# A change to a kernel

A Trainium2 kernel in raw Bass. Each change is traced through the code before it is run; then its result is given, and at the end why.

## The inputs

From the reference program:

~~~python
D_MODEL = 2048
BATCH = 1
SEQ = 256
DEPTH = 1
DEC_BATCH = 8
DEC_SEQ = 4
PAST_LEN = 2048
PAGE_SIZE = 128
HG_HEADS = 16
HG_KDIM = 128
HG_VDIM = D_MODEL // HG_HEADS
HG_CHUNK = 64
ML_HEADS = 8
ML_VDIM = D_MODEL // ML_HEADS
ML_QKDIM = ML_VDIM // 2
ML_CHUNK = 64
D_FF = ((8 * D_MODEL // 3 + 255) // 256) * 256
CONV_W = 3
EPS = 1e-6
HG_KW = HG_HEADS * HG_KDIM
HG_VW = HG_HEADS * HG_VDIM
ML_QKW = ML_HEADS * ML_QKDIM
ML_VW = ML_HEADS * ML_VDIM
IN_SPLITS = (HG_KW, HG_KW, HG_VW, HG_VW, ML_QKW, ML_QKW, ML_VW, ML_HEADS, ML_HEADS, ML_VW, D_MODEL, D_MODEL)
D_IN = sum(IN_SPLITS)
kernel_name = 'hgrn2_mlstm_convffn_adaln_step'
_drawn_inputs = setup_inputs
def setup_inputs(seed: int = 0) -> dict:
    key = jax.random.key(seed)
    ks = jax.random.split(key, 24)
    nrm = lambda k, shape, s: jax.random.normal(k, shape, jnp.float32) * s
    D = D_MODEL
    return {
        'x_prompt': nrm(ks[0], (BATCH, SEQ, D), 1.0),
        'x_sample': nrm(ks[1], (DEC_BATCH, DEC_SEQ, D), 1.0),
        'c_prompt': nrm(ks[2], (BATCH, D), 1.0),
        'c_sample': nrm(ks[3], (DEC_BATCH, D), 1.0),
        'state_hgrn': nrm(ks[4], (DEPTH, DEC_BATCH, HG_HEADS, HG_KDIM, HG_VDIM), 0.5),
        'state_mlstm_C': nrm(ks[5], (DEPTH, DEC_BATCH, ML_HEADS, ML_QKDIM, ML_VDIM), 0.5),
        'state_mlstm_n': nrm(ks[6], (DEPTH, DEC_BATCH, ML_HEADS, ML_QKDIM), 0.5),
        'state_mlstm_m': nrm(ks[7], (DEPTH, DEC_BATCH, ML_HEADS), 1.0),
        'state_conv': nrm(ks[8], (DEPTH, DEC_BATCH, CONV_W - 1, D_FF), 1.0),
        'ada_w': nrm(ks[9], (DEPTH, D, 6 * D), 0.5 * D ** -0.5),
        'ada_b': nrm(ks[10], (DEPTH, 6 * D), 0.02),
        'w_in': nrm(ks[11], (DEPTH, D, D_IN), D ** -0.5),
        'hg_lb_logits': nrm(ks[12], (DEPTH + 1, HG_KW), 0.1),
        'hg_norm_w': 1.0 + nrm(ks[13], (DEPTH, HG_VW), 0.02),
        'ml_i_bias': nrm(ks[14], (DEPTH, ML_HEADS), 0.1),
        'ml_f_bias': jnp.linspace(3.0, 6.0, ML_HEADS, dtype=jnp.float32)[None, :] + nrm(ks[15], (DEPTH, ML_HEADS), 0.1),
        'ml_norm_w': 1.0 + nrm(ks[16], (DEPTH, ML_VW), 0.02),
        'w_out': nrm(ks[17], (DEPTH, D, D), D ** -0.5),
        'conv_w': nrm(ks[18], (DEPTH, CONV_W, D_FF), CONV_W ** -0.5),
        'conv_b': nrm(ks[19], (DEPTH, D_FF), 0.02),
        'w_up': nrm(ks[20], (DEPTH, D, 2 * D_FF), D ** -0.5),
        'w_down': nrm(ks[21], (DEPTH, D_FF, D), D_FF ** -0.5),
        'final_norm_w': 1.0 + nrm(ks[22], (D,), 0.02),
    }
def setup_inputs(seed=0):
    import zlib
    import numpy as np
    out = dict(_drawn_inputs(seed))
    spreads = {}
    factors = {'hg_norm_w': 8.0, 'ml_norm_w': 8.0, 'conv_b': 8.0, 'final_norm_w': 2.829}
    for name, (base, spread) in spreads.items():
        noise = np.random.default_rng([zlib.crc32(name.encode()), seed]).standard_normal(out[name].shape)
        drawn = base * np.exp(spread * noise) if base else spread * noise
        out[name] = __import__('jax').numpy.asarray(drawn.astype(out[name].dtype))
    for name, factor in factors.items():
        out[name] = (out[name] * factor).astype(out[name].dtype)
    return out
~~~

## The kernel

This version passes the check below. Parts that the changes do not touch are left out, as marked.

~~~python
from contextlib import ExitStack
import numpy as np
import concourse.bass as bass
from concourse import mybir
F32 = mybir.dt.float32
F32R = mybir.dt.float32r
I32 = mybir.dt.int32
ALU = mybir.AluOpType
ACT = mybir.ActivationFunctionType
P = 128
D = 2048
KT = D // P
TP = 256
NS = 8
LS = 4
TS = NS * LS
T = TP + TS
NB = 1 + NS
EPS = 1e-6
HH = 16
MH = 8
# ... lines 22 to 25 left out
SUB = 32
NSUB = TP // SUB
HSC = float(P) ** -0.5
# ... lines 29 to 31 left out
CONST_ALL = 31
FREE = 1
LEAD = 3
RING = 4
KC = 4
CN = 256
# ... lines 38 to 44 stand in the diff
N_ADA1 = (0, 0)
# ... lines 46 to 52 stand in the diff
    return base[0] + i * chunks, base[1] + i * pairs
def hg_base(i):
    return ahead(N_HG, i, HG_STEP, len(HG_BLOCKS) // 2)
def ml_base(i):
    return ahead(N_ML, i, ML_STEP, len(ML_BLOCKS) // 2)
def ada1_base(i):
    return ahead(N_ADA1, i, 8, 1)
def ada2_base(i):
    return ahead(N_ADA2, i, 8, 1)
def out_base(i):
    return ahead(N_OUT, i, 8, 1)
def up_base(i):
# ... lines 65 to 70 stand in the diff
ML_NSTEP = 12
def steps_at(k, first, chunks, nsteps, heads):
    return [(j, o) for j in range(heads) for o in range(nsteps)
            if first + (j * nsteps + o) * (chunks - first) // (heads * nsteps) == k]
def build(nc, x_prompt, x_sample, c_prompt, c_sample, state_hgrn, state_mlstm_C, state_mlstm_n, state_mlstm_m,
# ... lines 76 to 78 left out
    xT_spill = nc.dram_tensor("xT_spill", (P, KT * T), F32).ap()
    x1_spill = nc.dram_tensor("x1_spill", (P, KT * T), F32).ap()
    with ExitStack() as ctx:
        def sb(name, shape, dt=F32, stack=ctx):
            return stack.enter_context(nc.sbuf_tensor(name, shape, dt))
        def sem(name):
            return ctx.enter_context(nc.semaphore(name))
# ... lines 86 to 110 left out
        merged = sb("merged", [P, KT, T], stack=mixer)
# ... lines 112 to 120 left out
        bmask = sb("bmask", [TS, NS], stack=mixer)
# ... lines 122 to 128 left out
        xT = sb("xT", [P, KT, T], stack=setup)
# ... lines 130 to 140 left out
        hg_mem = ExitStack()
        S = sb("S", [P, 5, 4, T], stack=hg_mem)
        W = sb("W", [P, 5, 4, T], stack=hg_mem)
# ... lines 144 to 153 left out
        qs = sb("qs", [P, TP], stack=hg_mem)
        PT = sb("PT", [P, 2, P], stack=hg_mem)
        PTs = sb("PTs", [TS, TS], stack=hg_mem)
        Vt = sb("Vt", [P, 2, P], stack=hg_mem)
# ... lines 158 to 164 stand in the diff
        hg_mem.close()
        ml_mem = ExitStack()
        mS = sb("mS", [P, 5 * 4, T], stack=ml_mem)
        mW = sb("mW", [P, 12, T], stack=ml_mem)
# ... lines 169 to 210 left out
        R = ctx.enter_context(nc.psum_tensor("R", [P, 4, 512], F32))
# ... lines 212 to 215 left out
        used = sem("used")
        ada_rows = sem("ada_rows")
        ada_cols = sem("ada_cols")
        bank_free = [sem("bank_free0"), sem("bank_free1")]
        ld_c, ld_x, ld_par, ld_conv, ld_gw, ld_gs = (sem(n) for n in ("ld_c", "ld_x", "ld_par", "ld_conv", "ld_gw", "ld_gs"))
        const = sem("const")
        par_t, par_c = sem("par_t"), sem("par_c")
        c_silu, c_t, c_c, c_hi, c_lo = (sem(n) for n in ("c_silu", "c_t", "c_c", "c_hi", "c_lo"))
        cv_t, cv_c = sem("cv_t"), sem("cv_c")
# ... lines 225 to 240 stand in the diff
        ff_conv, ff_gelu, ff_y, ff_hi, ff_lo = (sem(n) for n in ("ff_conv", "ff_gelu", "ff_y", "ff_hi", "ff_lo"))
        tl_t, tl_c = sem("tl_t"), sem("tl_c")
        x2_m, x2_a, x2_sq, x2_acc = (sem(n) for n in ("x2_m", "x2_a", "x2_sq", "x2_acc"))
        y_w, y_t, y_c = sem("y_w"), sem("y_t"), sem("y_c")
        zab = sem("zab")
        ada_v = ada_w[0].rearrange("(kt p) n -> p kt n", p=P)
        win_v = w_in[0].rearrange("(kt p) n -> p kt n", p=P)
# ... lines 248 to 250 left out
        def known(eng, x):
            if not isinstance(x, int):
                eng.compute_val(x)
            return x
        def mid(a, n):
            return a.rearrange("p (a m) -> p a m", a=1).to_broadcast([a.shape[0], n, a.shape[1]])
        def rep_last(a, n):
            return a.rearrange("p (m a) -> p m a", a=1).to_broadcast([a.shape[0], a.shape[1], n])
# ... lines 259 to 264 left out
        def hg_cols(i):
# ... lines 266 to 275 stand in the diff
        def _(sp):
            def block256(N, b, view, col, chunks=4, first=False):
                for s in range(chunks):
                    k = chunks * b + s
                    if not first or k >= RING:
                        sp.wait_ge(lo_done, N[0] + k - 3)
                    sp.dma_start(raw[:, k % RING], view[:, KC * s:KC * (s + 1), bass.ds(col, CN)]).then_inc(landed[k % RING], 16)
            def pair(N, view, col, first=False):
# ... lines 284 to 298 stand in the diff
            with sp.Fori(0, 4) as i:
# ... lines 300 to 307 stand in the diff
                for u in range(2):
                    block256(up_base(i), u, up_v, FF * u + CN * i)
            with sp.Fori(0, 2) as i:
                for u in range(4):
                    block256(down_base(i), u, down_v, 1024 * i + CN * u, chunks=11)
            for tt in range(3):
                sp.wait_ge(y_c, 4 * (tt + 1))
                if tt < 2:
                    sp.dma_start(y_prompt[0, P * tt:P * (tt + 1), :], ytm[:, tt, :]).then_inc(st_y, 16)
# ... lines 317 to 329 stand in the diff
            mm = nc.tensor.matmul
            def tr(out, in_):
                return nc.tensor.transpose(out, in_, ident[0:in_.shape[0], 0:in_.shape[0]])
            def chunk(c, k, first, last, bank, hi, lo, kt0):
# ... lines 334 to 356 left out
            def stream(N, kinds, A0, hook=None):
                for b, kind in enumerate(kinds):
                    pe.wait_ge(bank_free[b % 2], N[1] + b // 2 + FREE)
                    for s in range(4):
                        k = 4 * b + s
                        if kind == "s":
                            chunk(N[0] + k, k, s == 0, s == 3, b % 2, xh, xl, KC * s)
                        else:
                            ada_chunk(N[0] + k, k, s == 0, s == 3, b % 2, KC * s)
                        if s == 1 and b and kinds[b - 1] == "a":
                            ada_turn(A0 + ada_before(b - 1, kinds), (b - 1) % 2)
                        if hook is not None:
                            hook(k)
                if kinds[-1] == "a":
                    ada_turn(A0 + ada_before(len(kinds) - 1, kinds), (len(kinds) - 1) % 2)
# ... lines 372 to 412 left out
            for g in range(2):
                for kt in range(KT):
                    pe.wait_ge(xlo, kt // KC + 1)
                    cols = slice(MH * g, MH * (g + 1))
                    o = R[0:MH, g, 0:T]
                    mm(o, gwh[:, kt, cols], xh[:, kt, :], start=kt == 0, stop=False)
# ... lines 419 to 425 stand in the diff
                    for t in range(2):
# ... lines 427 to 432 stand in the diff
                            pe.wait_ge(hg["y"], n + FREE)
                        for t in range(2):
# ... lines 435 to 444 stand in the diff
                    pe.wait_ge(hg["s0"], 16 * (n + 1))
                    for t in range(2):
                        mm(R[:, 2, P * t:P * (t + 1)], Vt[:, t, :], PT[:, t, :], start=t == 0, stop=False, skip_group_check=True)
                    for c in range(1, NSUB):
                        mm(R[:, 2, SUB * c:SUB * (c + 1)], Sst[:, c - 1, :], qs[:, SUB * c:SUB * (c + 1)], start=False, stop=False, skip_group_check=True)
                    mm(R[:, 2, TP:T], Vts[:, :], PTs[:, :], start=False, stop=False, skip_group_check=True)
# ... lines 451 to 456 stand in the diff
                if o == 8:
                    pe.wait_ge(hg["sq"], n + 1)
                    mm(R[:, 3, 0:T], ones[:, :], lf[:, :], start=True, stop=True).then_inc(hg["ms"], 1)
            def ml_step(j, o, n, i):
                q, k = mW[:, j, :], mW[:, 2 + j, :]
                if o == 1:
                    pe.wait_ge(ml["lr"], n + 1)
                    pe.wait_ge(ml["c2"], n + FREE)
# ... lines 465 to 471 stand in the diff
                    for t in range(2):
                        tr(R[:, 3, P * t:P * (t + 1)], k[:, P * t:P * (t + 1)])
                    tr(R[0:TS, 3, TP:TP + P], k[:, TP:T]).then_inc(ml["kT"], 1)
                if o == 4:
                    pe.wait_ge(ml["k"], 3 * (n + 1))
                    pe.wait_ge(ml["pre"], 2 * (i + 1))
# ... lines 478 to 485 left out
                if o == 6:
# ... lines 487 to 490 left out
                    for v in range(3):
                        bank = 1 + v
# ... lines 493 to 503 left out
                if o == 8:
# ... lines 505 to 515 left out
                    for u in range(2):
                        x = mm(R[:, 2 + u, :], mK[0:TS, 2, :], mVx[:, 2 * u:2 * u + 2, :].rearrange("p a b -> p (a b)"), start=True, stop=True)
                    x.then_inc(ml["st1"], 1)
                if o == 10:
                    pe.wait_ge(ml["c"], 4 * (n + 1) + FREE)
# ... lines 521 to 527 stand in the diff
                for t in range(3):
                    w = P if t < 2 else TS
                    x = tr(R[0:w, 0, 32 * g + MH * t:32 * g + MH * (t + 1)], merged[0:MH, 8 + 5 * g, P * t:P * t + w])
            x.then_inc(row_t, 1)
            pe.wait_ge(row_c, 6)
# ... lines 533 to 554 stand in the diff
            pe.wait_ge(xlo, 8)
            with pe.Fori(0, 4) as i:
                stream(out_base(i), "ss", 0)
            pe.wait_ge(x1_acc, 4 + FREE)
# ... lines 559 to 600 left out
        def _(act):
# ... lines 602 to 704 left out
            def stream(N, kinds, dst, hook):
                for b, kind in enumerate(kinds):
                    for s in range(4):
                        k = 4 * b + s
                        hi(N, k + LEAD)
                        if s == 3:
                            act.wait_ge(used, N[0] + k + 1 + FREE)
                            if kind == "s":
                                A(dst(b - ada_before(b, kinds)), ps[:, b % 2, :, 0:T], ACT.Copy).then_inc(bank_free[b % 2], 1)
                            else:
                                ada_rows_of(b % 2)
# ... lines 716 to 723 stand in the diff
                if k == 0:
# ... lines 725 to 735 stand in the diff
                    act.wait_ge(hg["sig"], 4 * (i + 1))
                    A(lf[:, :], W[:, 1, j, :], ACT.Ln, bias=onec[:, 0:1], scale=lbc[:, 0, bass.ds(h, 1)]).then_inc(hg["logf"], 1)
                if o == 1:
                    act.wait_ge(hg["bm"], 2 * (n + 1))
                    act.wait_ge(hg["out"], n + FREE)
                    A(e1[:, :], bm[:, :], ACT.Exp).then_inc(hg["exp"], 1)
                    A(e2[:, :], bm[:, :], ACT.Exp, scale=-1.0).then_inc(hg["exp"], 1)
                    A(er[:, :], seq(bc[:, 0:TP], SUB)[:, :, SUB // 2 - 1], ACT.Exp).then_inc(hg["exp"], 1)
                if o == 3:
                    act.wait_ge(hg["tr"], 2 * (n + 1))
                    A(Vt[:, :, :], R[:, 1, 0:TP].rearrange("p (a b) -> p a b", a=2), ACT.Copy).then_inc(hg["tok"], 1)
                    A(Vts[:, :], R[0:TS, 1, TP:TP + P], ACT.Copy).then_inc(hg["tok"], 1)
                    A(Kt[:, :, :], R[:, 2, 0:TP].rearrange("p (a b) -> p a b", a=2), ACT.Copy).then_inc(hg["tok"], 1)
                    A(Kts[:, :], R[0:TS, 2, TP:TP + P], ACT.Copy).then_inc(hg["tok"], 1)
                if o == 7:
                    act.wait_ge(hg["o"], n + 1)
                    A(lf[:, :], R[:, 2, 0:T], ACT.Square).then_inc(hg["sq"], 1)
                if o == 8:
                    act.wait_ge(hg["ms"], n + 1)
                    A(bc[:, :], R[:, 3, 0:T], ACT.Ln, bias=epsc[:, 0:1], scale=1.0 / P).then_inc(hg["rstd"], 1)
                    act.wait_ge(hg["rstd"], 2 * n + 1 + FREE)
                    A(e2[:, :], bc[:, :], ACT.Exp, scale=-0.5).then_inc(hg["rstd"], 1)
            def ml_block(i):
                def dst(u):
                    if i is not None:
                        act.wait_ge(ml["pre"], 2 * (i + 1))
                    return mS[:, 2 * u:2 * u + 2, :]
                return dst
            def ml_prologue(k, i):
                if k == 0:
# ... lines 766 to 776 stand in the diff
                    act.wait_ge(ml["kT"], n + 1)
                    for t in range(3):
                        w = P if t < 2 else TS
                        A(mK[0:w, t, :], R[0:w, 3, P * t:P * (t + 1)], ACT.Copy, scale=wkcol[0:w, t, bass.ds(h, 1)]).then_inc(ml["k"], 1)
# ... lines 781 to 797 left out
                if o == 9:
                    act.wait_ge(ml["ms"], n + 1)
# ... lines 800 to 806 stand in the diff
                for t in range(3):
                    w = P if t < 2 else TS
                    A(dst[0:w, t, :], R[0:w, 0, 32 * g + MH * t:32 * g + MH * (t + 1)], ACT.Copy).then_inc(row_c, 1)
            with act.Fori(0, 3) as i:
                def hook(k):
# ... lines 812 to 814 left out
                stream(hg_base(i + 1), HG_BLOCKS, hg_block(i), hook)
            def hook(k):
                hg_prologue(k, 3)
# ... lines 818 to 824 stand in the diff
            with act.Fori(0, 2) as i:
                def hook(k):
# ... lines 827 to 830 left out
            def hook(k):
# ... lines 832 to 834 left out
            stream(ml_base(3), ML_BLOCKS, ml_block(2), hook)
            def hook(k):
# ... lines 837 to 843 stand in the diff
            act.wait_ge(used, N_ADA2[0] + FREE)
            for g in range(4):
                A(xh[:, 4 * g:4 * g + 4, :], merged[:, 4 * g:4 * g + 4, :], ACT.Copy).then_inc(xhi, 1)
# ... lines 847 to 895 left out
        def _(dve):
# ... lines 897 to 927 left out
            def stream(N, kinds, A0, hook):
                for b, kind in enumerate(kinds):
                    for s in range(4):
                        k = 4 * b + s
                        lo(N, k + LEAD)
                        if s == 1 and b and kinds[b - 1] == "a":
                            n = A0 + ada_before(b - 1, kinds)
                            ada_block(n, (b - 1) % 2, 2 * n)
                        hook(k)
                if kinds[-1] == "a":
                    n = A0 + ada_before(len(kinds) - 1, kinds)
                    ada_block(n, (len(kinds) - 1) % 2, 2 * n)
# ... lines 940 to 989 left out
            def hg_step(j, o, n, i):
                h = n
                if o == 0:
# ... lines 993 to 996 left out
                    v = seq(bc[:, 0:TP], SUB)
                    TT(seq(bm[:, 0:TP], SUB), v, v[:, :, SUB // 2 - 1:SUB // 2].to_broadcast([P, NSUB, SUB]), ALU.subtract).then_inc(hg["bm"], 1)
# ... lines 999 to 1005 stand in the diff
                    count = known(dve, n + 1)
                    dve.wait_ge(const, CONST_ALL)
                    dve.wait_ge(hg["scores"], count)
                    nc.vector.copy_predicated(PT[:, :, :], mid(hmask[:, :], 2), R[:, 0, 0:TP].rearrange("p (a b) -> p a b", a=2)).then_inc(hg["pt"], 1)
                    nc.vector.copy_predicated(PTs[:, :], hmask_s[:, :], R[0:TS, 0, TP:T]).then_inc(hg["pt"], 1)
# ... lines 1011 to 1017 stand in the diff
                        STT(Sst[:, c, :], Sst[:, c - 1, :], dec[:, c:c + 1], R[:, 3 if c < 4 else 1, P * (c % 4):P * (c % 4 + 1)], ALU.mult, ALU.add).then_inc(hg["state"], 1)
# ... lines 1019 to 1025 left out
            def ml_step(j, o, n, i):
# ... lines 1027 to 1053 left out
                if o == 9:
                    dve.wait_ge(ml["r"], 2 * (n + 1))
                    for v in range(2):
# ... lines 1057 to 1063 stand in the diff
                    TT(nnew[:, 1:NB, bass.ds(h, 1)], ndec[:, :].rearrange("p (b a) -> p b a", a=1), R[:, 1, MV + 1:MV + 1 + NS].rearrange("p (b a) -> p b a", a=1), ALU.add).then_inc(ml["c"], 1)
                if o == 11:
                    dve.wait_ge(ml["st2"], n + 1)
# ... lines 1067 to 1098 stand in the diff
            dve.wait_ge(back_x, 16)
            with dve.Fori(0, 4) as i:
# ... lines 1101 to 1163 left out
                w = P if e < 8 else TS
                nc.vector.tensor_copy(ytm[0:w, e // 4, 512 * (e % 4):512 * (e % 4) + 512], R[0:w, 1 + e % 3, :]).then_inc(y_c, 1)
# ... lines 1166 to 1172 stand in the diff
                cnt[0] += 1
                ins.then_inc(const, 1)
                pool.wait_ge(const, cnt[0])
# ... lines 1176 to 1200 left out
            cst_(nc.gpsimd.memset(bmask[:, :], 1.0))
            cst_(SEL(out=bmask[:, :], in_=bmask[:, :], compare_op=ALU.is_ge, fill=0.0, base=0, pattern=[[-LS, NS]], channel_multiplier=1))
# ... lines 1203 to 1234 stand in the diff
                    G(seq(kh[:, 0:TP], SUB), seq(kt_[:, 0:TP], SUB), seq(e1[:, 0:TP], SUB)[:, :, SUB - 1:SUB].to_broadcast([P, NSUB, SUB]), ALU.mult).then_inc(hg["dk"], 1)
                    G(seq(kh[:, TP:T], LS), seq(kt_[:, TP:T], LS), seq(e1[:, TP:T], LS)[:, :, LS - 1:LS].to_broadcast([P, NS, LS]), ALU.mult).then_inc(hg["dk"], 1)
                    G(seq(qs[:, :], SUB), seq(qt[:, 0:TP], SUB), rep_last(er[:, :], SUB), ALU.mult).then_inc(hg["dk"], 1)
                    G(dec[:, :], er[:, :], seq(e1[:, 0:TP], SUB)[:, :, SUB - 1], ALU.mult).then_inc(hg["dk"], 1)
                if o == 3:
                    count = known(pool, 4 * (n + 1))
# ... lines 1241 to 1249 stand in the diff
                if o == 9:
                    pool.wait_ge(hg["y"], n + 1 + FREE)
                    G(merged[:, bass.ds(h, 1), :].rearrange("p a b -> p (a b)"), e1[:, :], W[:, 3, j, :], ALU.mult).then_inc(hg["out"], 1)
                    count = known(pool, n + 1 + FREE)
                    pool.wait_ge(const, CONST_ALL)
# ... lines 1255 to 1262 stand in the diff
                pool.wait_ge(ml["sig"], count)
                pool.wait_ge(ml["out"], 4 * i + FREE)
                G(mW[:, 8:12, :], mW[:, 8:12, :], mS[:, 12:16, :], ALU.mult).then_inc(ml["pre"], 1)
# ... lines 1266 to 1272 stand in the diff
                    G(mVx[:, :, :], mid(mV[0:TS, 2, :], NS), rep_last(bmask[:, :], MV), ALU.mult).then_inc(ml["vx"], 1)
                if o == 7:
                    pool.wait_ge(ml["num"], n + 1)
                    G(C0[:, :, :], C0[:, :, :], rep_last(es[:, TS:TS + NS], MV), ALU.mult).then_inc(ml["cs"], 1)
                    G(ndec[:, :].rearrange("p (b a) -> p b a", a=1), es[:, TS:TS + NS].rearrange("p (b a) -> p b a", a=1), n0v[:, :, bass.ds(h, 1)], ALU.mult).then_inc(ml["cs"], 1)
                if o == 10:
                    pool.wait_ge(ml["y"], 2 * (n + 1))
                    G(hh[:, :, :], hh[:, :, :], mW[:, 8 + 2 * j:10 + 2 * j, :], ALU.mult).then_inc(ml["out"], 1)
                    pool.wait_ge(ml["out"], 2 * n + 1 + FREE)
                    mg = merged[:, bass.ds(2 * h, 2), :]
                    G(mg, mg, hh[:, :, :], ALU.add).then_inc(ml["out"], 1)
                if o == 11:
                    count = known(pool, n + 1 + FREE)
                    pool.wait_ge(const, CONST_ALL)
# ... lines 1287 to 1294 stand in the diff
                for k in range(HG_STEP):
                    for j, o in HG_AT[k]:
                        hg_step(j, o, 4 * i + j, i)
            hg_prologue(3)
# ... lines 1299 to 1305 stand in the diff
                    for j, o in ML_AT[k]:
# ... lines 1307 to 1310 left out
                    ml_step(j, o, 6 + j, 3)
# ... lines 1312 to 1318 stand in the diff
            with pool.Fori(0, 4) as i:
                pool.wait_ge(x1_sq, i + 1)
                pool.wait_ge(x1_acc, i + FREE)
                G(sqacc[:, :, :], sqacc[:, :, :], mixo[:, bass.ds(4 * i, 4), :], ALU.add).then_inc(x1_acc, 1)
            pool.wait_ge(x1_a, 8)
            pool.dma_start(x1_spill, xT2[:].rearrange("p a b -> p (a b)")).then_inc(spill_1, 16)
            pool.wait_ge(xlo, 12)
            pool.wait_ge(st_n, 32)
            nc.gpsimd.memset(abuf[:, :, 0:2], 0.0).then_inc(zab, 1)
            with pool.Fori(0, 22) as i:
                count = known(pool, 6 * i + FREE)
# ... lines 1330 to 1336 left out
                count = known(pool, N_UP[1] + i + 1 + FREE)
# ... lines 1338 to 1376 left out
~~~

## The check

Each version is built for the chip and then run in the instruction-level simulator with its race detector on. The run must end, and the outputs must be finite and agree with the reference within bounds. A version can fail by a data race, a semaphore race, a deadlock, NaN or inf, wrong values, a read of memory that it has not written, or a refusal by the build. The simulator fills memory that was never written with NaN and refuses most reads of bytes that still belong to an earlier tile.

## Change 1, to the kernel above

~~~diff
--- before.py
+++ after.py
@@ -38,7 +38,7 @@
 C_HQ, C_HF, C_HI, C_HG = 0, 2048, 4096, 6144
 C_MQ, C_MK, C_MV, C_MI, C_MF, C_MO = 8192, 9216, 10240, 12288, 12296, 12304
 C_GA, C_GB = 14352, 16400
-HG_BLOCKS = "ssssssssss"
+HG_BLOCKS = "ssassssassss"
 ML_BLOCKS = "ssassassasas"
 HG_STEP = 4 * len(HG_BLOCKS)
 ML_STEP = 4 * len(ML_BLOCKS)
@@ -46,7 +46,7 @@
 N_HG = (64, 8)
 N_ML = (N_HG[0] + 4 * HG_STEP, N_HG[1] + 4 * len(HG_BLOCKS) // 2)
 N_ADA2 = (N_ML[0] + 4 * ML_STEP, N_ML[1] + 4 * len(ML_BLOCKS) // 2)
-N_OUT = (N_ADA2[0] + 64, N_ADA2[1] + 8)
+N_OUT = (N_ADA2[0] + 32, N_ADA2[1] + 4)
 N_UP = (N_OUT[0] + 32, N_OUT[1] + 4)
 N_DOWN = (N_UP[0] + 176, N_UP[1] + 22)
 def ahead(base, i, chunks, pairs):
@@ -65,6 +65,9 @@
     return ahead(N_UP, i, 8, 1)
 def down_base(i):
     return ahead(N_DOWN, i, 44, 2)
+A_HG = 16
+A_ML = A_HG + 4 * HG_BLOCKS.count("a")
+A_ADA2 = A_ML + 4 * ML_BLOCKS.count("a")
 def ada_before(b, kinds):
     return kinds[:b].count("a")
 HG_NSTEP = 10
@@ -158,7 +161,6 @@
         Vts = sb("Vts", [TS, P], stack=hg_mem)
         Kt = sb("Kt", [P, 2, P], stack=hg_mem)
         Kts = sb("Kts", [TS, P], stack=hg_mem)
-        Vx = sb("Vx", [P, 2, 4, P], stack=hg_mem)
         Vxs = sb("Vxs", [TS, NS, P], stack=hg_mem)
         Sst = sb("Sst", [P, NSUB, P], stack=hg_mem)
         S0 = sb("S0", [P, NS, P], stack=hg_mem)
@@ -225,16 +227,16 @@
         x_t, x_c = sem("x_t"), sem("x_c")
         sq_done, ms_done, rs_done, xn_done = (sem(n) for n in ("sq_done", "ms_done", "rs_done", "xn_done"))
         sc_one, md_p, md_s, xhi, xlo = (sem(n) for n in ("sc_one", "md_p", "md_s", "xhi", "xlo"))
-        spill_x, back_x, spill_1, back_1 = (sem(n) for n in ("spill_x", "back_x", "spill_1", "back_1"))
+        back_x, spill_1, back_1 = (sem(n) for n in ("back_x", "spill_1", "back_1"))
         lb_a, lb_d = sem("lb_a"), sem("lb_d")
         gw_hi, gw_lo, gmm, row_a, row_d, row_t, row_c = (sem(n) for n in ("gw_hi", "gw_lo", "gmm", "row_a", "row_d", "row_t", "row_c"))
-        st_m, st_n, st_y, st_cv = sem("st_m"), sem("st_n"), sem("st_y"), [sem("st_cv0"), sem("st_cv1")]
+        st_n, st_y, st_cv = sem("st_n"), sem("st_y"), [sem("st_cv0"), sem("st_cv1")]
         hg = {n: sem("hg_" + n) for n in ("zero", "sig", "pre", "logf", "b", "bm", "exp", "qk", "dk", "scores", "tr", "pt",
                                           "tok", "vx", "u", "state", "o", "us", "sq", "scaled", "snew", "ms", "rstd",
-                                          "y", "out", "s0", "st", "stored")}
+                                          "y", "out", "s0", "st")}
         ml = {n: sem("ml_" + n) for n in ("sig", "pre", "lr", "bc", "qk", "kT", "e", "k", "arg", "d", "p", "q", "vT", "v",
                                           "vx", "num", "dn", "h", "cs", "sq", "ms", "st1", "st2", "r", "y", "c", "c2",
-                                          "out", "c0", "st", "stored")}
+                                          "out", "c0", "st")}
         n_t, n_c = sem("n_t"), sem("n_c")
         x1_m, x1_a, x1_sq, x1_acc = (sem(n) for n in ("x1_m", "x1_a", "x1_sq", "x1_acc"))
         ab_ready, ab_lead, ab_tail = sem("ab_ready"), sem("ab_lead"), sem("ab_tail")
@@ -266,10 +268,10 @@
             return [c + 512 * i + 256 * u for c in (C_HQ, C_HF, C_HI, C_HG, C_GA) for u in range(2)]
         def ml_cols(i):
             return [C_MQ + 256 * i, C_MK + 256 * i] + [c + 512 * i + 256 * u for c in (C_MV, C_MO, C_GB) for u in range(2)]
-        HG_AT = [steps_at(k, 2, HG_STEP, HG_NSTEP, 4) for k in range(HG_STEP)]
+        HG_AT = [steps_at(k, 3, HG_STEP, HG_NSTEP, 4) for k in range(HG_STEP)]
         HG_AT_ML = [steps_at(k, 2, ML_STEP, HG_NSTEP, 4) for k in range(ML_STEP)]
         ML_AT = [steps_at(k, 2, ML_STEP, ML_NSTEP, 2) for k in range(ML_STEP)]
-        ML_AT_ADA = [steps_at(k, 2, 64, ML_NSTEP, 2) for k in range(64)]
+        ML_AT_ADA = [steps_at(k, 2, 32, ML_NSTEP, 2) for k in range(32)]
         bias_row = par[:, 0, :]
         block = ctx.enter_context(nc.Block())
         @block.sync
@@ -284,15 +286,19 @@
                 for u in range(2):
                     block256(N, u, view, col + CN * u, first=first)
             def hg_stream(i):
-                for u, col in enumerate(hg_cols(i)):
-                    block256(hg_base(i), u, win_v, col)
+                for b, kind in enumerate(HG_BLOCKS):
+                    a = ada_before(b, HG_BLOCKS)
+                    if kind == "s":
+                        block256(hg_base(i), b, win_v, hg_cols(i)[b - a])
+                    else:
+                        block256(hg_base(i), b, ada_v, CN * (A_HG + 2 * i + a))
             def ml_stream(i):
                 for b, kind in enumerate(ML_BLOCKS):
                     a = ada_before(b, ML_BLOCKS)
                     if kind == "s":
                         block256(ml_base(i), b, win_v, ml_cols(i)[b - a])
                     else:
-                        block256(ml_base(i), b, ada_v, 4096 + 1024 * i + CN * a)
+                        block256(ml_base(i), b, ada_v, CN * (A_ML + 4 * i + a))
             pair(ada1_base(0), ada_v, 0, first=True)
             with sp.Fori(1, 8) as i:
                 pair(ada1_base(i), ada_v, 512 * i)
@@ -300,8 +306,8 @@
                 hg_stream(i)
             with sp.Fori(0, 4) as i:
                 ml_stream(i)
-            with sp.Fori(0, 8) as i:
-                pair(ada2_base(i), ada_v, 8192 + 512 * i)
+            with sp.Fori(0, 4) as i:
+                pair(ada2_base(i), ada_v, CN * A_ADA2 + 512 * i)
             with sp.Fori(0, 4) as i:
                 pair(out_base(i), out_v, 512 * i)
             with sp.Fori(0, 22) as i:
@@ -317,13 +323,11 @@
                 else:
                     sp.dma_start(y_sample.rearrange("b t d -> (b t) d"), ytm[0:TS, 2, :]).then_inc(st_y, 16)
             sp.wait_ge(st_y, 48)
-            sp.wait_ge(st_m, 32)
             sp.wait_ge(st_n, 32)
             sp.wait_ge(st_cv[0], 32 * 6)
             sp.wait_ge(st_cv[1], 32 * 5)
-            sp.wait_ge(hg["st"], 32 * HH)
-            sp.wait_ge(ml["st"], 32 * MH)
-            sp.wait_ge(spill_x, 16)
+            sp.wait_ge(hg["st"], 32 * (HH + 1))
+            sp.wait_ge(ml["st"], 32 * (MH + 1))
             sp.wait_ge(spill_1, 16)
         @block.tensor
         def _(pe):
@@ -419,7 +423,7 @@
                     mm(o, gwh[:, kt, cols], xl[:, kt, :], start=False, stop=False)
                     x = mm(o, gwl[:, kt, cols], xh[:, kt, :], start=False, stop=kt == KT - 1)
             x.then_inc(gmm, 1)
-            def hg_step(j, o, n):
+            def hg_step(j, o, n, i):
                 if o == 2:
                     pe.wait_ge(hg["qk"], 2 * (n + 1))
                     pe.wait_ge(hg["snew"], n + FREE)
@@ -427,6 +431,7 @@
                         x = mm(R[:, 0, P * t:P * (t + 1)], kt_[:, P * t:P * (t + 1)], qt[:, P * t:P * (t + 1)], start=True, stop=True)
                     x = mm(R[0:TS, 0, TP:T], kt_[:, TP:T], qt[:, TP:T], start=True, stop=True)
                     x.then_inc(hg["scores"], 1)
+                    pe.wait_ge(hg["pre"], 2 * (i + 1))
                     for dst, src, s in ((1, W[:, 2, j, :], 0), (2, kh, 1)):
                         if s:
                             pe.wait_ge(hg["dk"], 4 * (n + 1))
@@ -435,10 +440,13 @@
                             tr(R[:, dst, P * t:P * (t + 1)], src[:, P * t:P * (t + 1)])
                         tr(R[0:TS, dst, TP:TP + P], src[:, TP:T]).then_inc(hg["tr"], 1)
                 if o == 4:
-                    pe.wait_ge(hg["vx"], 5 * (n + 1))
+                    pe.wait_ge(hg["tok"], 4 * (n + 1))
                     pe.wait_ge(hg["rstd"], 2 * n + FREE)
                     for t, bank in ((0, 3), (1, 1)):
-                        mm(R[:, bank, :], Kt[:, t, :], Vx[:, t].rearrange("p a b -> p (a b)"), start=True, stop=True).then_inc(hg["u"], 1)
+                        for u in range(4):
+                            rows_ = slice(SUB * u, SUB * (u + 1))
+                            x = mm(R[:, bank, P * u:P * (u + 1)], Kt[rows_, t, :], Vt[rows_, t, :], start=True, stop=True, tile_position=(SUB * u, 0))
+                        x.then_inc(hg["u"], 1)
                 if o == 6:
                     pe.wait_ge(hg["pt"], 2 * (n + 1))
                     pe.wait_ge(hg["state"], 8 * (n + 1))
@@ -451,6 +459,7 @@
                     for b in range(NS):
                         x = mm(R[:, 2, TP + LS * b:TP + LS * (b + 1)], S0[:, b, :], qt[:, TP + LS * b:TP + LS * (b + 1)], start=False, stop=b == NS - 1, skip_group_check=True)
                     x.then_inc(hg["o"], 1)
+                    pe.wait_ge(hg["vx"], n + 1)
                     for u in range(2):
                         x = mm(R[:, u, :], Kts[:, :], Vxs[:, 4 * u:4 * u + 4, :].rearrange("p a b -> p (a b)"), start=True, stop=True)
                     x.then_inc(hg["us"], 1)
@@ -465,7 +474,7 @@
                     pe.wait_ge(ml["c"], 4 * n + FREE)
                     mm(Rf[:, 0:512], ones8[:, :], mLR[:, 0:512], start=True, stop=True)
                     mm(Rf[:, 512:LRW], ones8[:, :], mLR[:, 512:LRW], start=True, stop=True).then_inc(ml["bc"], 1)
-                    pe.wait_ge(ml["sig"], 4 * (i + 1))
+                    pe.wait_ge(ml["sig"], 4 * i + 2)
                     mm(R[:, 2, 0:TP], k[:, 0:P], q[:, 0:TP], start=True, stop=True)
                     mm(R[:, 2, TP:TP + P], k[:, P:TP], q[:, P:TP], start=True, stop=True)
                     mm(R[0:TS, 2, 3 * P:3 * P + TS], k[:, TP:T], q[:, TP:T], start=True, stop=True).then_inc(ml["qk"], 1)
@@ -521,7 +530,7 @@
                     for u in range(2):
                         x = mm(R[:, 2 + u, :], mK[0:TS, 2, :], mVx[:, 4 + 2 * u:6 + 2 * u, :].rearrange("p a b -> p (a b)"), start=True, stop=True)
                     x.then_inc(ml["st2"], 1)
-            stream(hg_base(0), HG_BLOCKS, 0)
+            stream(hg_base(0), HG_BLOCKS, A_HG)
             pe.wait_ge(row_d, ROW_T)
             pe.wait_ge(row_a, 6)
             for g in range(2):
@@ -533,22 +542,22 @@
             with pe.Fori(0, 3) as i:
                 def hook(k):
                     for j, o in HG_AT[k]:
-                        hg_step(j, o, 4 * i + j)
-                stream(hg_base(i + 1), HG_BLOCKS, 0, hook)
+                        hg_step(j, o, 4 * i + j, i)
+                stream(hg_base(i + 1), HG_BLOCKS, A_HG + 2 + 2 * i, hook)
             def hook(k):
                 for j, o in HG_AT_ML[k]:
-                    hg_step(j, o, 12 + j)
-            stream(ml_base(0), ML_BLOCKS, 16, hook)
+                    hg_step(j, o, 12 + j, 3)
+            stream(ml_base(0), ML_BLOCKS, A_ML, hook)
             pe.wait_ge(hg["out"], HH + FREE)
             with pe.Fori(0, 3) as i:
                 def hook(k):
                     for j, o in ML_AT[k]:
                         ml_step(j, o, 2 * i + j, i)
-                stream(ml_base(i + 1), ML_BLOCKS, 20 + 4 * i, hook)
+                stream(ml_base(i + 1), ML_BLOCKS, A_ML + 4 + 4 * i, hook)
             def hook(k):
                 for j, o in ML_AT_ADA[k]:
                     ml_step(j, o, 6 + j, 3)
-            stream(ada2_base(0), "a" * 16, 32, hook)
+            stream(ada2_base(0), "a" * 8, A_ADA2, hook)
             pe.wait_ge(ml["c"], 4 * MH + FREE)
             pe.wait_ge(ml["c2"], MH + FREE)
             nc.tensor.transpose(R[0:NB * MH, 1, 0:P], nnew[:].rearrange("p a b -> p (a b)"), ident[:, :]).then_inc(n_t, 1)
@@ -716,8 +725,10 @@
                         hook(k)
             def hg_block(i):
                 def dst(u):
-                    if i is not None:
-                        act.wait_ge(hg["pre"], 4 * i + (1, 1, 2, 3, 4)[u // 2])
+                    if i is not None and u == 0:
+                        act.wait_ge(hg["sig"], 4 * (i + 1))
+                    if i is not None and u == 4:
+                        act.wait_ge(hg["pre"], 2 * (i + 1))
                     return S[:, u // 2, 2 * (u % 2):2 * (u % 2) + 2, :]
                 return dst
             def hg_prologue(k, i):
@@ -725,11 +736,11 @@
                     for p in range(2):
                         act.wait_ge(bank_free[p], hg_base(i + 1)[1] + FREE)
                     act.wait_ge(hg["out"], 4 * i + FREE)
-                    A(W[:, 0], S[:, 0], ACT.Sigmoid).then_inc(hg["sig"], 1)
                     A(W[:, 1], S[:, 1], ACT.Sigmoid, scale=-1.0).then_inc(hg["sig"], 1)
+                    A(W[:, 4], S[:, 4], ACT.Sigmoid).then_inc(hg["sig"], 1)
                 if k == 1:
-                    A(W[:, 3], S[:, 3], ACT.Sigmoid).then_inc(hg["sig"], 1)
-                    A(W[:, 4], S[:, 4], ACT.Sigmoid).then_inc(hg["sig"], 1)
+                    A(W[:, 0], S[:, 0], ACT.Silu).then_inc(hg["sig"], 1)
+                    A(W[:, 3], S[:, 3], ACT.Silu).then_inc(hg["sig"], 1)
             def hg_step(j, o, n, i):
                 h = n
                 if o == 0:
@@ -766,11 +777,11 @@
                     for p in range(2):
                         act.wait_ge(bank_free[p], ml_base(i + 1)[1] + FREE)
                     act.wait_ge(ml["out"], 4 * i + FREE)
+                    A(mW[:, 0:2, :], mS[:, 0:2, :], ACT.Copy, scale=HSC).then_inc(ml["sig"], 1)
+                    A(mW[:, 2:4, :], mS[:, 2:4, :], ACT.Copy).then_inc(ml["sig"], 1)
+                if k == 1:
                     A(mW[:, 8:12, :], mS[:, 8:12, :], ACT.Sigmoid).then_inc(ml["sig"], 1)
                     A(mS[:, 12:16, :], mS[:, 12:16, :], ACT.Sigmoid).then_inc(ml["sig"], 1)
-                if k == 1:
-                    A(mW[:, 0:2, :], mS[:, 0:2, :], ACT.Copy, scale=HSC).then_inc(ml["sig"], 1)
-                    A(mW[:, 2:4, :], mS[:, 2:4, :], ACT.Copy).then_inc(ml["sig"], 1)
             def ml_step(j, o, n, i):
                 h = n
                 if o == 2:
@@ -800,7 +811,7 @@
                     A(em[:, :], R[:, 0, 0:T], ACT.Ln, bias=epsc[:, 0:1], scale=1.0 / MV).then_inc(ml["r"], 1)
                     act.wait_ge(ml["r"], 2 * n + 1)
                     A(dn[:, :], em[:, :], ACT.Exp, scale=-0.5).then_inc(ml["r"], 1)
-            act.wait_ge(spill_x, 16)
+            act.wait_ge(ml["st"], 32)
             stream(hg_base(0), HG_BLOCKS, hg_block(None), lambda k: None)
             act.wait_ge(row_t, 1)
             for g, dst in ((0, acol), (1, wkcol)):
@@ -818,7 +829,7 @@
                 for j, o in HG_AT_ML[k]:
                     hg_step(j, o, 12 + j, 3)
             def first_ml_block(u):
-                act.wait_ge(hg["pre"], 4 * 3 + 4)
+                act.wait_ge(hg["pre"], 2 * 4)
                 return mS[:, 2 * u:2 * u + 2, :]
             stream(ml_base(0), ML_BLOCKS, first_ml_block, hook)
             act.wait_ge(hg["out"], HH + FREE)
@@ -837,7 +848,7 @@
                 ml_prologue(k, 3)
                 for j, o in ML_AT_ADA[k]:
                     ml_step(j, o, 6 + j, 3)
-            stream(ada2_base(0), "a" * 16, None, hook)
+            stream(ada2_base(0), "a" * 8, None, hook)
             act.wait_ge(n_t, 1)
             A(ntok[:, :], R[0:NB * MH, 1, 0:P], ACT.Copy).then_inc(n_c, 1)
             act.wait_ge(ml["out"], 2 * MH + FREE)
@@ -999,7 +1010,7 @@
                     nc.vector.tensor_copy(bm[:, TP:T], bc[:, TP:T]).then_inc(hg["bm"], 1)
                 if o == 1:
                     dve.wait_ge(hg["exp"], 3 * (n + 1))
-                    dve.wait_ge(hg["pre"], 4 * (i + 1))
+                    dve.wait_ge(hg["sig"], 4 * (i + 1))
                     STT(qt[:, :], W[:, 0, j, :], HSC, e1[:, :], ALU.mult, ALU.mult).then_inc(hg["qk"], 1)
                     STT(kt_[:, :], W[:, 1, j, :], lbc[:, 1, bass.ds(h, 1)], e2[:, :], ALU.mult, ALU.mult).then_inc(hg["qk"], 1)
                 if o == 3:
@@ -1011,7 +1022,7 @@
                 if o == 5:
                     dve.wait_ge(hg["u"], 2 * (n + 1))
                     dve.wait_ge(hg["dk"], 4 * (n + 1))
-                    dve.wait_ge(hg["stored"], n + FREE)
+                    dve.wait_ge(hg["st"], 32 * (n + 1))
                     nc.vector.tensor_copy(Sst[:, 0, :], R[:, 3, 0:P]).then_inc(hg["state"], 1)
                     for c in range(1, NSUB):
                         dve.wait_ge(hg["state"], 8 * n + c)
@@ -1057,7 +1068,7 @@
                         STT(hh[:, v, :], hh[:, v, :], mlw[:, v, bass.ds(h, 1)], dn[:, :], ALU.mult, ALU.mult).then_inc(ml["y"], 1)
                     dve.wait_ge(ml["st1"], n + 1)
                     dve.wait_ge(ml["cs"], 2 * (n + 1))
-                    dve.wait_ge(ml["stored"], n + FREE)
+                    dve.wait_ge(ml["st"], 32 * (n + 1))
                     TT(C0[:, 0:4, :].rearrange("p a b -> p (a b)"), C0[:, 0:4, :].rearrange("p a b -> p (a b)"), Rf[:, 1024:2048], ALU.add).then_inc(ml["c"], 1)
                     nc.vector.tensor_copy(Cp[:, :], R[:, 1, 0:MV]).then_inc(ml["c"], 1)
                     nc.vector.tensor_copy(nnew[:, 0, bass.ds(h, 1)], R[:, 1, MV:MV + 1]).then_inc(ml["c"], 1)
@@ -1067,32 +1078,32 @@
                     TT(C0[:, 4:8, :].rearrange("p a b -> p (a b)"), C0[:, 4:8, :].rearrange("p a b -> p (a b)"), Rf[:, 1024:2048], ALU.add).then_inc(ml["c2"], 1)
             n0v = par[:, 3, 44:108].rearrange("p (b h) -> p b h", h=MH)
             mlw = par[:, 1, 16:32].rearrange("p (h v) -> p v h", v=2)
-            stream(hg_base(0), HG_BLOCKS, 0, lambda k: None)
-            dve.wait_ge(hg["zero"], 3)
+            stream(hg_base(0), HG_BLOCKS, A_HG, lambda k: None)
+            dve.wait_ge(hg["zero"], 2)
             with dve.Fori(0, 3) as i:
                 def hook(k):
                     for j, o in HG_AT[k]:
                         hg_step(j, o, 4 * i + j, i)
-                stream(hg_base(i + 1), HG_BLOCKS, 0, hook)
+                stream(hg_base(i + 1), HG_BLOCKS, A_HG + 2 + 2 * i, hook)
             def hook(k):
                 for j, o in HG_AT_ML[k]:
                     hg_step(j, o, 12 + j, 3)
-            stream(ml_base(0), ML_BLOCKS, 16, hook)
+            stream(ml_base(0), ML_BLOCKS, A_ML, hook)
             dve.wait_ge(hg["out"], HH + FREE)
-            dve.wait_ge(hg["st"], 32 * HH)
+            dve.wait_ge(hg["st"], 32 * (HH + 1))
             with dve.Fori(0, 2) as i:
                 def hook(k):
                     for j, o in ML_AT[k]:
                         ml_step(j, o, 2 * i + j, i)
-                stream(ml_base(i + 1), ML_BLOCKS, 20 + 4 * i, hook)
+                stream(ml_base(i + 1), ML_BLOCKS, A_ML + 4 + 4 * i, hook)
             def hook(k):
                 for j, o in ML_AT[k]:
                     ml_step(j, o, 4 + j, 2)
-            stream(ml_base(3), ML_BLOCKS, 28, hook)
+            stream(ml_base(3), ML_BLOCKS, A_ML + 12, hook)
             def hook(k):
                 for j, o in ML_AT_ADA[k]:
                     ml_step(j, o, 6 + j, 3)
-            stream(ada2_base(0), "a" * 16, 32, hook)
+            stream(ada2_base(0), "a" * 8, A_ADA2, hook)
             for g in range(4):
                 dve.wait_ge(xhi, 4 + g + 1)
                 TT(xl[:, 4 * g:4 * g + 4, :], merged[:, 4 * g:4 * g + 4, :], xh[:, 4 * g:4 * g + 4, :].bitcast(F32), ALU.subtract).then_inc(xlo, 1)
@@ -1166,7 +1177,7 @@
         @block.gpsimd
         def _(pool):
             G, SEL = nc.gpsimd.tensor_tensor, nc.gpsimd.affine_select
-            for s in (hg["out"], hg["stored"], ml["out"], ml["stored"], x1_acc, ab_tail):
+            for s in (hg["out"], ml["out"], x1_acc, ab_tail):
                 pool.sem_inc(s, FREE)
             cnt = [0]
             def cst_(ins):
@@ -1203,32 +1214,32 @@
             cst_(SEL(out=bmask[:, :], in_=bmask[:, :], compare_op=ALU.is_ge, fill=0.0, base=LS - 1, pattern=[[LS, NS]], channel_multiplier=-1))
             assert cnt[0] == CONST_ALL
             pool.wait_ge(x_c, KT)
-            pool.dma_start(xT_spill, xT[:].rearrange("p a b -> p (a b)")).then_inc(spill_x, 16)
+            for half in range(2):
+                pool.dma_start(xT_spill[:, half * KT * T // 2:(half + 1) * KT * T // 2],
+                               xT[:, 8 * half:8 * half + 8, :].rearrange("p a b -> p (a b)")).then_inc(ml["st"], 16)
             pool.wait_ge(row_d, ROW_WK)
             with nc.allow_non_contiguous_dma(reason="72 values"):
-                pool.dma_start(m_p[0].rearrange("b h -> h b"), merged[0:MH, 11, 0:1]).then_inc(st_m, 16)
-                pool.dma_start(m_s[0].rearrange("b h -> h b"), merged[0:MH, 11, 1:NB]).then_inc(st_m, 16)
+                pool.dma_start(m_p[0].rearrange("b h -> h b"), merged[0:MH, 11, 0:1]).then_inc(hg["st"], 16)
+                pool.dma_start(m_s[0].rearrange("b h -> h b"), merged[0:MH, 11, 1:NB]).then_inc(hg["st"], 16)
             pool.wait_ge(xlo, 4)
-            pool.wait_ge(spill_x, 16)
-            pool.wait_ge(st_m, 32)
+            pool.wait_ge(ml["st"], 32)
+            pool.wait_ge(hg["st"], 32)
             pool.wait_ge(cv_c, 2)
             pool.wait_ge(gmm, 1)
             pool.wait_ge(row_t, 1)
             nc.gpsimd.memset(PT[:, :, :], 0.0).then_inc(hg["zero"], 1)
             nc.gpsimd.memset(PTs[:, :], 0.0).then_inc(hg["zero"], 1)
-            nc.gpsimd.memset(Vx[:, :, :, :], 0.0).then_inc(hg["zero"], 1)
-            pool.wait_ge(hg["zero"], 3)
             def hg_prologue(i):
                 pool.wait_ge(hg["sig"], 4 * (i + 1))
                 pool.wait_ge(hg["out"], 4 * i + FREE)
-                G(W[:, 0], W[:, 0], S[:, 0], ALU.mult).then_inc(hg["pre"], 1)
+                G(W[:, 3], W[:, 3], W[:, 4], ALU.mult).then_inc(hg["pre"], 1)
                 nc.gpsimd.tensor_copy(W[:, 2], S[:, 2]).then_inc(hg["pre"], 1)
-                G(W[:, 3], W[:, 3], S[:, 3], ALU.mult).then_inc(hg["pre"], 1)
-                pool.wait_ge(hg["pre"], 4 * i + 3)
-                G(W[:, 3], W[:, 3], W[:, 4], ALU.mult).then_inc(hg["pre"], 1)
             def hg_step(j, o, n, i):
                 h = n
-                if o == 0:
+                if o == 2:
+                    count = known(pool, 32 * (n + 1))
+                    pool.wait_ge(const, CONST_ALL)
+                    pool.wait_ge(hg["st"], count)
                     pool.dma_start(S0[:, :, :], state_hgrn[0].rearrange("b h k v -> h k b v")[bass.ds(h, 1)].rearrange("o k b v -> (o k) b v")).then_inc(hg["s0"], 16)
                 if o == 1:
                     pool.wait_ge(hg["qk"], 2 * (n + 1))
@@ -1241,9 +1252,6 @@
                     pool.wait_ge(const, CONST_ALL)
                     pool.wait_ge(hg["tok"], count)
                     G(Vxs[:, :, :], mid(Vts[:, :], NS), rep_last(bmask[:, :], P), ALU.mult).then_inc(hg["vx"], 1)
-                    for u in range(4):
-                        rows_ = slice(SUB * u, SUB * (u + 1))
-                        nc.gpsimd.tensor_copy(Vx[rows_, :, u, :], Vt[rows_, :, :]).then_inc(hg["vx"], 1)
                 if o == 6:
                     pool.wait_ge(hg["o"], n + 1)
                     G(S0[:, :, :], S0[:, :, :], seq(e1[:, TP:T], LS)[:, :, LS - 1:LS].to_broadcast([P, NS, P]), ALU.mult).then_inc(hg["scaled"], 1)
@@ -1255,8 +1263,6 @@
                     pool.wait_ge(hg["snew"], count)
                     pool.dma_start(hg_s[0].rearrange("b h k v -> h k b v")[bass.ds(h, 1)].rearrange("o k b v -> (o k) b v"), S0[:, :, :]).then_inc(hg["st"], 16)
                     pool.dma_start(hg_p[0, 0, bass.ds(h, 1)].rearrange("o k v -> (o k) v"), Sst[:, NSUB - 1, :]).then_inc(hg["st"], 16)
-                    pool.wait_ge(hg["st"], 32 * (n + 1))
-                    pool.sem_inc(hg["stored"], 1)
             def ml_prologue(i):
                 count = known(pool, 4 * (i + 1))
                 pool.wait_ge(const, CONST_ALL)
@@ -1266,7 +1272,10 @@
                 nc.gpsimd.tensor_copy(mW[:, 4:8, :], mS[:, 4:8, :]).then_inc(ml["pre"], 1)
             def ml_step(j, o, n, i):
                 h = n
-                if o == 0:
+                if o == 2:
+                    count = known(pool, 32 * (n + 1))
+                    pool.wait_ge(const, CONST_ALL)
+                    pool.wait_ge(ml["st"], count)
                     pool.dma_start(C0[:, :, :], state_mlstm_C[0].rearrange("b h k v -> h k b v")[bass.ds(h, 1)].rearrange("o k b v -> (o k) b v")).then_inc(ml["c0"], 16)
                 if o == 5:
                     pool.wait_ge(ml["v"], 2 * (n + 1))
@@ -1287,8 +1296,6 @@
                     pool.wait_ge(ml["c2"], count)
                     pool.dma_start(C_s[0].rearrange("b h k v -> h k b v")[bass.ds(h, 1)].rearrange("o k b v -> (o k) b v"), C0[:, :, :]).then_inc(ml["st"], 16)
                     pool.dma_start(C_p[0, 0, bass.ds(h, 1)].rearrange("o k v -> (o k) v"), Cp[:, :]).then_inc(ml["st"], 16)
-                    pool.wait_ge(ml["st"], 32 * (n + 1))
-                    pool.sem_inc(ml["stored"], 1)
             n0v = par[:, 3, 44:108].rearrange("p (b h) -> p b h", h=MH)
             with pool.Fori(0, 3) as i:
                 hg_prologue(i)
@@ -1299,7 +1306,7 @@
             for k in range(ML_STEP):
                 for j, o in HG_AT_ML[k]:
                     hg_step(j, o, 12 + j, 3)
-            pool.wait_ge(hg["st"], 32 * HH)
+            pool.wait_ge(hg["st"], 32 * (HH + 1))
             with pool.Fori(0, 3) as i:
                 ml_prologue(i)
                 for k in range(ML_STEP):
@@ -1312,7 +1319,7 @@
             pool.wait_ge(n_c, 1)
             pool.dma_start(n_p[0, 0], ntok[0:MH, :]).then_inc(st_n, 16)
             pool.dma_start(n_s[0].rearrange("b h d -> (b h) d"), ntok[MH:, :]).then_inc(st_n, 16)
-            pool.wait_ge(ml["st"], 32 * MH)
+            pool.wait_ge(ml["st"], 32 * (MH + 1))
             pool.dma_start(xT2[:].rearrange("p a b -> p (a b)"), xT_spill).then_inc(back_x, 16)
             nc.gpsimd.memset(sqacc[:, :, :], 0.0).then_inc(zab, 1)
             pool.wait_ge(zab, 1)
~~~

### Trace

1. Hunks in order.
- `HG_BLOCKS` gains two "a" blocks: `HG_STEP` 40→48; `N_OUT` offset (32,4); new `A_HG`=16, `A_ML`=24, `A_ADA2`=40.
- `Vx` removed; semaphores `spill_x`, `st_m`, `stored` removed.
- `HG_AT` starts at 3; `ML_AT_ADA` spans 32 chunks.
- SP: ada columns re-indexed; final waits `32*(HH+1)`, `32*(MH+1)`.
- PE: `hg["pre"]` wait at o==2; o==4 becomes four row-tiled matmuls per bank (R banks 3, 1); `hg["vx"]` wait at o==6; `ml["sig"]` wait `4*i+2`; stream bases.
- ACT: `hg_block` waits; Silu replaces Sigmoid; `ml_prologue` reordered; `ml["st"]` 32; `pre` 8.
- DVE: waits on `sig`, `st`; `zero` 2; stream bases.
- Pool: spill split in two on `ml["st"]`; m stores on `hg["st"]`; shorter prologue; S0 and C0 loads moved from o==0 to o==2; `Vx` copies and `stored` increments removed.

2. Ada block count. HG streams cover 16+2i+a = 16..23, ML streams 24+4i+a = 24..39, ada2 40..47: 48 blocks of 256 = 12288 = 6·D. SP, PE and DVE agree: `A_HG + 2 + 2*i` for stream i+1, `A_ML + 12` for stream 3, and ada2 columns 10240+512i+256u. Four pairs of 8 chunks give (32,4). The block count 12 is even, so bank parity holds. `48 % RING` = 0. Closed by arithmetic.

3. Store counts. `hg["st"]` is 32 after the two m stores, and head n adds 32, so "all heads before n stored" is 32(n+1). Head 0 waits 32, head 7 waits 256, head 15 waits 512; the final value is 544 = 32·17. Can a later DMA fill an earlier count? Stores of head n follow Pool's o==2 wait for 32(n+1) in the same head, so every waited value is a complete total. `ml["st"]` behaves alike: 32 from the two spill halves, final 288 = 32·9. The back-load of `xT_spill` waits 288, which includes the spill.

4. S0 load at o==2. Pool waits `st` 32(n+1), so the store reading S0 of head n−1 is done. PE reads S0 after `hg["s0"]` 16(n+1). DVE writes `Sst` after the same `st` value. C0 follows the same pattern; its `c0` reader wait is in lines left out. `known` is followed by the `const` wait as at other uses.

5. Removed wait `pool.wait_ge(hg["zero"], 3)`. It ordered Pool's `Vx` copies behind the memset, and `Vx` is gone. `PT`/`PTs` are next written by DVE after `zero` 2, which equals two increments.

6. Prologue values. Before: W0 = sigmoid(S0)·S0, W3 = sigmoid(S3)·S3·sigmoid(S4). Now W0 = Silu(S0), W3 = Silu(S3)·W4. The values match, and Silu is a listed activation. `pre` counts 2 per group: PE waits 2(i+1), the last is 8, matching `2 * 4`. DVE reads W0, W1 after `sig` 4(i+1). ACT overwrites S0,S1 after `sig` 4(i+1), and S2.. at u==4 after `pre` 2(i+1). The first `dst` call is at k=3, after the prologue at k=0,1, so the self-wait is satisfiable. Pool's read of W3 at o==9 follows `y`, which follows PE's `pre` wait. W2's rewrite in group i+1 follows `out` 4(i+1)+FREE. Closed.

7. Does the step schedule deadlock? Position = 3+(10j+o)·45//40: j=0 gives o0→3, o1→4, o2→5, o4→7, o6→9; j=3,o9→46. Pool's order is prologue, o1, o2, o3; nothing in it waits on a later step. The u==4 wait falls at b=5, k=23, long after `pre`. In `HG_AT_ML`, o0 is at k=2, after k=1. The ada helper lines are left out.

8. `ml["sig"]` 4i+2. The two copies into `mW[0:4]` now come first, so 4i+2 means q and k are written: 2, 6, 10, 14. The next increments come from later ACT instructions on the same strict-FIFO queue. Pool still waits 4(i+1) for the sigmoids. No finding here.

9. `vx` is now one increment per head and PE waits n+1 before reading `Vxs`. `Kt`, `Vt` are read after `tok` 4(n+1). ACT's rewrite of `Vt` in head n+1 follows `tr` 2(n+2), posted by PE transposes after head n's matmuls; the Trainium skill, "TensorE: Matmul & The Clock Gate", states that matmuls start and end in program order, so that edge holds.

10. The new o==4 matmuls, for t=0, bank 3:
- u=0: partitions 0–31 of `Kt`,`Vt`, tile (0,0), output `R[:,3,0:128]`.
- u=1: partitions 32–63, tile (32,0), columns 128–255.
- u=2: tile (64,0), columns 256–383.
- u=3: partitions 96–127, tile (96,0), columns 384–511.
Each has K=32, M=128, N=128, so all four quadrants of one bank are written. Row positions match the operand start partitions, and the column position 0 matches the output. Values: each block is Kt_uᵀ·Vt_u, the same as the zero-padded `Vx` product. Each `start=True` clears bits only, and nothing accumulates, so data of earlier blocks stays.

11. Do the four writes collide? They are issued back to back: `x = mm(...)` in `for u in range(4)`, with no `wait_ge` inside and one `then_inc` after the loop. The TensorE page shows row tiles starting about 4 ns apart and overlapping, with outputs meant for one bank per row tile. Order of start and end does not separate them in time. The Trainium skill, "PSUM — Partial Sum Buffer", states that different row tiles cannot access one bank at the same time, that software must synchronise them, and that such writes into one bank × quadrant raise the collision error at four or more fp32 columns. Here the width is 128, at disjoint columns of the same bank. No line separates u from u+1. The same occurs for t=1 in bank 1. It first happens at head 0, k=7 of the second HG stream, on every head after.

12. Weighing. Counts, values and SBUF ordering close in steps 2–9. The only open fault is the same-bank conflict among row tiles in step 11, certain on every schedule at head 0. Whether it is reported at build or in the run rests on builder behaviour not in the printed lines; the operands themselves are legal, so the forecast is a PSUM bank conflict, reported as a data race.

Verdict before the run: it fails with a data race (chance of passing: 30 in 100).

### Result

The version failed with a data race.

~~~text
PsumBankConflict: PSUM bank conflict (core 0): PE WRITE(R) and the earlier PE WRITE(R) both use PSUM bank 7, partitions 0-31, and nothing orders them: the earlier instruction is PE instruction #2004 and engine PE is only synchronized with PE instructions through #1955. PSUM collision: two Tensor Engine matmuls from different row tiles (stationary operands at SBUF partitions 0 and 32, tiling mode 32x128) write the same PSUM bank quadrant (partitions 0-127 and 0-127) without ordering. The PE array runs different row tiles of one tiling mode concurrently; on trn2 this is NRT error 1004 (PSUM_COLLISION) at 4 or more fp32 columns per matmul and silently wrong sums at 1-2 columns.
Prior Instruction I-3313 :  PE Matmult wait:S[hg_rstd]>=R[PE_tmp_3310] out=[dt.float32@R_set+1536:[[2048, 128], [1, 128]]] in=[dt.float32@Vt_set:[[256, 32], [1, 128]], dt.float32@Kt_set:[[256, 32], [1, 128]]] start_tensor_calc=True stop_tensor_calc=True tile_size=(32, 128) tile_position=(0, 0) 
Current Instruction I-3314 :  PE Matmult out=[dt.float32@R_set+1664:[[2048, 128], [1, 128]]] in=[dt.float32@Vt_set+8192:[[256, 32], [1, 128]], dt.float32@Kt_set+8192:[[256, 32], [1, 128]]] start_tensor_calc=True stop_tensor_calc=True tile_size=(32, 128) tile_position=(32, 0) 
~~~

## Trying a fix

Step 11 found it: I-3313 at `tile_position=(0, 0)` and I-3314 at (32, 0) write bank 7, which is `R[:, 3]`, at 1536 and 1664 with no wait between. Each row tile needs its own bank: block u can take `R[:, u]`, with t choosing columns.

~~~diff
--- before.py
+++ after.py
@@ -443,8 +443,9 @@
                     pe.wait_ge(hg["tok"], 4 * (n + 1))
                     pe.wait_ge(hg["rstd"], 2 * n + FREE)
-                    for t, bank in ((0, 3), (1, 1)):
+                    pe.wait_ge(hg["pt"], 2 * (n + 1))
+                    for t in range(2):
                         for u in range(4):
                             rows_ = slice(SUB * u, SUB * (u + 1))
-                            x = mm(R[:, bank, P * u:P * (u + 1)], Kt[rows_, t, :], Vt[rows_, t, :], start=True, stop=True, tile_position=(SUB * u, 0))
+                            x = mm(R[:, u, P * t:P * (t + 1)], Kt[rows_, t, :], Vt[rows_, t, :], start=True, stop=True, tile_position=(SUB * u, 0))
                         x.then_inc(hg["u"], 1)
                 if o == 6:
@@ -1024,8 +1025,8 @@
                     dve.wait_ge(hg["dk"], 4 * (n + 1))
                     dve.wait_ge(hg["st"], 32 * (n + 1))
-                    nc.vector.tensor_copy(Sst[:, 0, :], R[:, 3, 0:P]).then_inc(hg["state"], 1)
+                    nc.vector.tensor_copy(Sst[:, 0, :], R[:, 0, 0:P]).then_inc(hg["state"], 1)
                     for c in range(1, NSUB):
                         dve.wait_ge(hg["state"], 8 * n + c)
-                        STT(Sst[:, c, :], Sst[:, c - 1, :], dec[:, c:c + 1], R[:, 3 if c < 4 else 1, P * (c % 4):P * (c % 4 + 1)], ALU.mult, ALU.add).then_inc(hg["state"], 1)
+                        STT(Sst[:, c, :], Sst[:, c - 1, :], dec[:, c:c + 1], R[:, c % 4, P * (c // 4):P * (c // 4 + 1)], ALU.mult, ALU.add).then_inc(hg["state"], 1)
                 if o == 7:
                     dve.wait_ge(hg["us"], n + 1)
~~~

Row tile u now writes only bank u of `R`. `tok` frees banks 1 and 2, `rstd` bank 3, and the added `pt` wait bank 0, whose scores DVE reads at o == 3 without needing o == 4. DVE finds block c = 4t + u at bank c % 4, columns from 128t. At o == 6 `state` guards reuse of the banks. The remaining risk is a second fault that the collision hid, likely in left-out ada lines; a pass is more likely than not. Chance of passing: 72 in 100.

The patched version passed the check.

The run confirms that no second fault stops the simulator; the patched version was not run on a chip. The patch cures the fault: at `o == 4` bank u takes writes of row tile u alone, for both `t`. "Row tile u now writes only bank u" holds for that step only: at `o == 6` the matmuls on the 32-row `Vts` and `Kts` write banks 2, 0 and 1, after the `state` wait. "Each row tile needs its own bank" is too strong, since semaphore waits between the tiles would also do. Given up is the overlap of these matmuls with DVE's masked score copies, through the new `pt` wait; the `pt` wait at `o == 6` is now redundant.

## Why change 1 failed

The deciding rule is in the Trainium skill, "PSUM — Partial Sum Buffer": different row tiles may not access one bank at once, disjoint columns do not help, and software must order them. The width here is above the page's collision threshold, so a chip would raise the error too. Before the change one full-array matmul per bank read zero-padded `Vx`, so no two row tiles met.

The trace in hindsight. Step 11 decided it, on the layout of step 10. The result settles step 12's open point: the build accepts the operands and the run reports the conflict. The bank 1 conflict of step 11 was not reached; the patched version removes it together with the reported one. Steps 4 and 7 left the `c0` wait and the ada helpers unseen; the patched version keeps those changes, and also the `zero` and `vx` counts of steps 5 and 9, so its pass shows, for the simulator only, that these stop nothing; it does not prove each argument of those steps.

To carry over. When matmuls use different row tiles, as after splitting a full-array matmul by row `tile_position`, check which PSUM bank and quadrants each writes: different row tiles of one tiling mode that share a bank and quadrant need a wait or an explicit drain between them, or separate banks, even at disjoint columns.
